# A change to a kernel

A Trainium2 kernel in raw Bass for eight cores. Each change is traced through the code before it is run; then its result is given, and at the end why.

## The inputs

From the reference program:

~~~python
D_MODEL = 1024
BATCH = 1
SEQ = 1024
DEPTH = 1
DEC_BATCH = 8
DEC_SEQ = 1
PAST_LEN = 8192
PAGE_SIZE = 128
CHUNK = 128
GM_HEADS = 8
GM_DIM = D_MODEL // 2 // GM_HEADS
GM_WIDTH = GM_HEADS * GM_DIM
N_HEADS = 8
KV_HEADS = 2
HEAD_DIM = 64
GROUP = N_HEADS // KV_HEADS
WINDOW = 128
ATT_BLOCK = 128
ROPE_THETA = 10000.0
Q_WIDTH = N_HEADS * HEAD_DIM
KV_WIDTH = KV_HEADS * HEAD_DIM
D_FF = 3 * D_MODEL
CONV_W = 3
EPS = 1e-6
IN_WIDTH = 2 * GM_WIDTH + Q_WIDTH + 2 * KV_WIDTH + 2 * D_MODEL
kernel_name = 'hybrid_gmlp_swa_sink_convffn_step'
_drawn_inputs = setup_inputs
def setup_inputs(seed: int = 0) -> dict:
    key = jax.random.key(seed)
    ks = jax.random.split(key, 24)
    f32 = jnp.float32
    w_buf = min(WINDOW, PAST_LEN)
    nrm = lambda k, shape, s: jax.random.normal(k, shape, f32) * s
    return {
        'x_prompt': nrm(ks[0], (BATCH, SEQ, D_MODEL), 1.0),
        'x_sample': nrm(ks[1], (DEC_BATCH, DEC_SEQ, D_MODEL), 1.0),
        'cache_swa_k': nrm(ks[2], (DEPTH, DEC_BATCH, w_buf, KV_HEADS, HEAD_DIM), 1.0),
        'cache_swa_v': nrm(ks[3], (DEPTH, DEC_BATCH, w_buf, KV_HEADS, HEAD_DIM), 1.0),
        'state_ffn_conv': nrm(ks[4], (DEPTH, DEC_BATCH, CONV_W - 1, 2 * D_FF), 1.0),
        'g_mix': 1.0 + nrm(ks[5], (DEPTH, D_MODEL), 0.05),
        'w_in': nrm(ks[6], (DEPTH, D_MODEL, IN_WIDTH), D_MODEL ** -0.5),
        'ln_v_g': 1.0 + nrm(ks[7], (DEPTH, GM_WIDTH), 0.05),
        'ln_v_b': nrm(ks[8], (DEPTH, GM_WIDTH), 0.02),
        'w_s': nrm(ks[9], (DEPTH, GM_HEADS, CHUNK, CHUNK), CHUNK ** -0.5),
        'b_s': 1.0 + nrm(ks[10], (DEPTH, GM_HEADS, CHUNK), 0.1),
        'sinks': nrm(ks[11], (DEPTH, N_HEADS), 0.5),
        'w_pa': nrm(ks[12], (DEPTH, GM_WIDTH, D_MODEL), GM_WIDTH ** -0.5),
        'w_pb': nrm(ks[13], (DEPTH, Q_WIDTH, D_MODEL), Q_WIDTH ** -0.5),
        'w_o': nrm(ks[14], (DEPTH, D_MODEL, D_MODEL), D_MODEL ** -0.5),
        'g_ffn': 1.0 + nrm(ks[15], (DEPTH, D_MODEL), 0.05),
        'w_up': nrm(ks[16], (DEPTH, D_MODEL, 2 * D_FF), D_MODEL ** -0.5),
        'conv_w': nrm(ks[17], (DEPTH, CONV_W, 2 * D_FF), CONV_W ** -0.5),
        'conv_b': nrm(ks[18], (DEPTH, 2 * D_FF), 0.02),
        'w_down': nrm(ks[19], (DEPTH, D_FF, D_MODEL), D_FF ** -0.5),
        'g_final': 1.0 + nrm(ks[20], (D_MODEL,), 0.05),
    }
def setup_inputs(seed=0):
    import zlib
    import numpy as np
    out = dict(_drawn_inputs(seed))
    spreads = {}
    factors = {'ln_v_b': 2.959, 'sinks': 8.0, 'conv_b': 3.944}
    for name, (base, spread) in spreads.items():
        noise = np.random.default_rng([zlib.crc32(name.encode()), seed]).standard_normal(out[name].shape)
        drawn = base * np.exp(spread * noise) if base else spread * noise
        out[name] = __import__('jax').numpy.asarray(drawn.astype(out[name].dtype))
    for name, factor in factors.items():
        out[name] = (out[name] * factor).astype(out[name].dtype)
    return out
~~~

## The kernel

This version passes the check below. Parts that the changes do not touch are left out, as marked.

~~~python
import numpy as np
import concourse.bass as bass
from concourse import mybir
F32 = mybir.dt.float32
F16 = mybir.dt.float16
ALU = mybir.AluOpType
ACT = mybir.ActivationFunctionType
AX = mybir.AxisListType
CORES = 8
P = 128
D = 1024
SEQ = 1024
HALO = 2
EX = HALO + 1
T = P + EX
S = T - 1
TP = P + HALO
TK = T + P
KT = D // P
GMW = 512
HEADS, KVH, HD = 8, 2, 64
GRP = HEADS // KVH
SCALE = HD ** -0.5
DFF = 3 * D
NPAIR = DFF // P
EPS = 1e-6
MASKED = -1.0e30
ER = EX * HEADS
CH = 2 * KT * P
NW = 7
NH = 6
W_UP, X_UP = 256.0, 16.0
# ... lines 33 to 47 stand in the diff
EARLY, MOST = 10, 2
LATE = 22
def build(nc, x_own, x_prev, w_all, cols, rope, eye, lnv, ws_t, ws_ex, bs_t, mask, mask_ex, sink_rows, sink_ex,
          k_cache, v_cache, conv_par, conv_state,
          y, k_prompt, v_prompt, gm_prompt, gm_sample, k_sample, v_sample, v_new, conv_new):
    def sb(name, shape, dt=F32):
        return nc.alloc_sbuf_tensor(name, shape, dt)
    def sem(name):
        return nc.alloc_semaphore(name)
    W = sb("W", [P, NW, CH])
    Wh, Wl = sb("Wh", [P, NH, CH], F16), sb("Wl", [P, NH, CH], F16)
    X = sb("X", [P, KT, T])
    H = sb("H", [P, KT, T])
    Hh, Hl = sb("Hh", [P, KT, T], F16), sb("Hl", [P, KT, T], F16)
    ssum = sb("ssum", [P, TK])
# ... lines 63 to 69 stand in the diff
    band, bandE = sb("band", [P, 2 * P]), sb("bandE", [ER, T + P])
    Qz, Pe = sb("Qz", [P, EX, HEADS]), sb("Pe", [ER, T + P])
    PTe, PTx = sb("PTe", [P, 2, ER]), sb("PTx", [EX, ER])
    Kc, Vc = sb("Kc", [P, P + 1]), sb("Vc", [P, P])
    snk, snE = sb("snk", [P, 2, HEADS]), sb("snE", [ER, 2])
    mx, nm, sm, es, ri = (sb(n, [P, KVH, GRP]) for n in ("mx", "nm", "sm", "es", "ri"))
    stE = sb("stE", [ER, 6])
    bst, mv, lnr = sb("bst", [P, 2, 6]), sb("mv", [P, 2, 2]), sb("lnr", [P, 3, 2])
    vn, vnE = sb("vn", [P, GMW]), sb("vnE", [EX, GMW])
    wsE = sb("wsE", [EX, HEADS, EX])
    YB = sb("YB", [P, GRP, T])
# ... lines 81 to 85 left out
    size = lambda *n: (4 * int(np.prod(n)) + 31) // 32 * 32
    at = lambda name, shape, offset, dt=F32: nc.alloc_sbuf_tensor_at(name, shape, dt, offset=offset)
    R_X = base
    Xp, MG = at("Xp", [P, KT, P], R_X), at("MG", [P, KT, T], R_X)
    R_H0 = R_X + size(KT, T)
    H0, sig, sq = at("H0", [P, KT, TK], R_H0), at("sig", [P, 2 * KT, T], R_H0), at("sq", [P, KT, T], R_H0)
    R_Q = R_H0 + size(2 * KT, T)
    Q, Qsw = at("Q", [P, GRP, T], R_Q), at("Qsw", [P, GRP, T], R_Q + size(GRP, T))
    H1 = at("H1", [P, KT, T], R_Q)
# ... lines 95 to 100 stand in the diff
    PT = at("PT", [P, KVH, 2, GRP * P], R_A + size(16, P))
    R_B = R_A + size(32, P)
    lnvb = at("lnvb", [P, 2, GMW], R_B)
    ws = at("ws", [P, HEADS, P], R_B + size(2, GMW))
    R_C = R_B + size(2, GMW) + size(HEADS, P)
    gvT, bs, U, YA = (at(n, [P, 4, T], R_C + i * size(4, T)) for i, n in enumerate(("gvT", "bs", "U", "YA")))
    MGh, MGl = (at(n, [P, KT, T], R_A + i * size(KT, T), F16) for i, n in enumerate(("MGh", "MGl")))
# ... lines 108 to 113 left out
    PS = nc.alloc_psum_tensor("PS", [P, 8, 512], F32)
    PH = PS[:, :, :].rearrange("p b (h c) -> p b h c", h=2)
    def half(b, h, c0=0, c1=T):
        return PS[:, b, 256 * h + c0:256 * h + c1]
    def blk(b):
        return slice(b * P, (b + 1) * P)
    rows_of = (slice(0, HD), slice(HD, P))
    w_in = [sem(f"w_in{i}") for i in range(NW)]
    x_in = [sem("x_in0"), sem("x_in1"), sem("x_in2")]
    cols_in, eye_in, rope_in, band_in, sink_in, cache_in = (
        sem("cols_in"), sem("eye_in"), sem("rope_in"), sem("band_in"), sem("sink_in"), sem("cache_in"))
    lnv_in, ws_in, bs_in, conv_in = sem("lnv_in"), sem("ws_in"), sem("bs_in"), sem("conv_in")
    stored = sem("stored")
    w0_in = sem("w0_in")
    hi_done, lo_done, w_used = sem("hi_done"), sem("lo_done"), sem("w_used")
# ... lines 129 to 134 stand in the diff
    qz_rdy, kc_rdy, s_done, masked, nm_done, esin_done, exp_done, es_done, pn_done, pt_done, pt_rdy, pv_done, yb_rdy = (
        sem("qz_rdy"), sem("kc_rdy"), sem("s_done"), sem("masked"), sem("nm_done"), sem("esin_done"), sem("exp_done"),
        sem("es_done"), sem("pn_done"), sem("pt_done"), sem("pt_rdy"), sem("pv_done"), sem("yb_rdy"))
    se_done, maskedE, nmE_done, expE_done, pnE_done, ptE_done, ptE_rdy, pvE_done, ybE_rdy = (
        sem("se_done"), sem("maskedE"), sem("nmE_done"), sem("expE_done"), sem("pnE_done"), sem("ptE_done"),
        sem("ptE_rdy"), sem("pvE_done"), sem("ybE_rdy"))
    gv_rdy, gvt_done, lnv_done, lns_done, vn_rdy, tri_done, mix_done, ya_mix, u_rdy, ya_rdy, y_hi, ys_rdy = (
        sem("gv_rdy"), sem("gvt_done"), sem("lnv_done"), sem("lns_done"), sem("vn_rdy"), sem("tri_done"),
        sem("mix_done"), sem("ya_mix"), sem("u_rdy"), sem("ya_rdy"),
        sem("y_hi"), sem("ys_rdy"))
    th_done, mb_done, ma_done, mg_rdy, mg_hi, ms_rdy, x1_rdy, h1_rdy = (
        sem("th_done"), sem("mb_done"), sem("ma_done"), sem("mg_rdy"), sem("mg_hi"), sem("ms_rdy"),
        sem("x1_rdy"), sem("h1_rdy"))
    z_dve, z_act, cs_done, c0_done, tap1_done, conv_done, gelu_done, gt_done, g_hi, g_rdy, cnew_done, cq_rdy = (
        sem("z_dve"), sem("z_act"), sem("cs_done"), sem("c0_done"), sem("tap1_done"), sem("conv_done"),
        sem("gelu_done"), sem("gt_done"), sem("g_hi"), sem("g_rdy"), sem("cnew_done"), sem("cq_rdy"))
# ... lines 151 to 160 left out
    assert all(c in part for c in range(C_PB, C_O))
# ... lines 162 to 166 left out
    def back(c):
        return BACK if c in part else 1.0
# ... lines 169 to 175 left out
    def _(sp):
        def load_w(c):
            if c >= NW:
                old = c - NW
                sp.wait_ge(*((lo_done, part[old] + 1) if old in part else (w_used, old + 1)))
            sp.dma_start(W[:, c % NW, :], w_all[c]).then_inc(w_in[c % NW], 16)
        def load_x(i):
            sp.dma_start(X[:, 4 * i:4 * i + 4, :], x_own[:, 4 * i:4 * i + 4, :]).then_inc(x_in[i], 16)
        load_x(0)
# ... lines 185 to 212 stand in the diff
        sp.wait_ge(v_ev, 1)
        sp.dma_start(v_prompt, Vt[:, 0:P]).then_inc(stored, 16)
        sp.wait_ge(kc_rdy, 1)
        sp.dma_start(k_sample, Kc[:, 1:P + 1]).then_inc(stored, 16)
        sp.wait_ge(cache_in, 32)
        sp.dma_start(v_sample, Vc[:, :]).then_inc(stored, 16)
        sp.wait_ge(v_rdy, 1)
        sp.dma_start(v_new, VE[EX - 1:EX, :]).then_inc(stored, 16)
        sp.wait_ge(vn_rdy, 2)
        sp.dma_start(gm_prompt, vn[:, :]).then_inc(stored, 16)
        sp.dma_start(gm_sample, vnE[EX - 1:EX, :]).then_inc(stored, 16)
        for c in range(20, CHUNKS):
            load_w(c)
        sp.wait_ge(cnew_done, NPAIR + 1)
        sp.dma_start(conv_new, cnew[:, :, :, :]).then_inc(stored, 16)
# ... lines 228 to 232 left out
    def _(act):
        A = nc.scalar.activation
        n_hi = [0]
        def split_hi(n=1, used=CHUNKS):
            for _ in range(min(n, room(used) - n_hi[0])):
                s = n_hi[0]
                c = SPLIT[s]
                act.wait_ge(w_in[c % NW], 16 * (c // NW + 1))
                if s >= NH:
                    act.wait_ge(w_used, SPLIT[s - NH] + 1)
                A(Wh[:, s % NH, :], W[:, c % NW, :], ACT.Copy, scale=W_UP).then_inc(hi_done, 1)
                n_hi[0] += 1
        def split_hi_until(c, used):
            split_hi(max(0, min(MOST, split_until(c) - n_hi[0])), used)
        def norm_root(n, c):
            act.wait_ge(v_done, n)
            A(root[:, c], var[:, c], ACT.Sqrt).then_inc(root_done, 1)
        def split_h(n):
            act.wait_ge(h_rdy, n)
            A(Hh[:, :, :], H[:, :, :], ACT.Copy, scale=X_UP).then_inc(h_hi, 1)
        act.dma_start(colsb[:, :, :], cols).then_inc(cols_in, 16)
        for i in range(2):
            act.wait_ge(x_in[i], 16)
            A(sq1[:, 4 * i:4 * i + 4, 0:T], X[:, 4 * i:4 * i + 4, :], ACT.Square).then_inc(sq_done, 1)
# ... lines 257 to 263 stand in the diff
            return last
# ... lines 265 to 295 stand in the diff
                .then_inc(th_done, 1)
        def probs(g):
            act.wait_ge(pt_done, g + 1)
            A(PT[:, g, :, :], PS[:, 1 + 2 * g:3 + 2 * g, :], ACT.Copy).then_inc(pt_rdy, 1)
        def attended(g):
# ... lines 301 to 321 stand in the diff
            split_hi(MERGE_SPLITS[i])
            act.wait_ge(mg_rdy, i + 1)
            A(MGh[:, 2 * i:2 * i + 2, :], MG[:, 2 * i:2 * i + 2, :], ACT.Copy, scale=X_UP * MERGED).then_inc(mg_hi, 1)
        for i in range(4):
            split_hi(O_HI_SPLITS[i])
            act.wait_ge(x1_rdy, i + 1)
            A(sq[:, 2 * i:2 * i + 2, 0:T], X[:, 2 * i:2 * i + 2, :], ACT.Square).then_inc(sq_done, 1)
# ... lines 329 to 332 left out
        def conv0(j):
            if j >= NCC:
                act.wait_ge(gt_done, j - NCC + 1)
            if j >= UNNORMED:
                act.wait_ge(w_used, C_UP + j + 1)
                A(z[:, j % NCC, :, :], PH[:, up_bank(j), :, 0:T], ACT.Copy, scale=back(C_UP + j)).then_inc(z_act, 1)
            act.wait_ge(*z_of(j))
            for s in range(2):
                last = A(cc[:, j % NCC, s, :], z[:, j % NCC, s, :], ACT.Identity, scale=cpar[:, j, s, 2:3],
                         bias=cpar[:, j, s, 3:4])
# ... lines 343 to 378 left out
    def _(dve):
        V = nc.vector
        TT, STT, TS = V.tensor_tensor, V.scalar_tensor_tensor, V.tensor_scalar
        link = Link(dve, dve_step)
        n_lo = [0]
        def split_lo(n=1, used=CHUNKS):
            for _ in range(min(n, room(used) - n_lo[0])):
                s = n_lo[0]
                dve.wait_ge(hi_done, s + 1)
                STT(Wl[:, s % NH, :], W[:, SPLIT[s] % NW, :], W_UP, Wh[:, s % NH, :], ALU.mult, ALU.subtract)\
                    .then_inc(lo_done, 1)
                n_lo[0] += 1
        def split_lo_until(c, used):
            split_lo(max(0, min(MOST, split_until(c) - n_lo[0])), used)
        def newton(v, s, t, out, steps_sem, steps):
            link(V.reciprocal(t, v))
            dve.wait_ge(steps_sem, steps)
            link(TT(t, t, s, ALU.mult))
            link(STT(s, s, -0.5, t, ALU.mult, ALU.mult))
            return STT(out, s, 1.5, t, ALU.add, ALU.mult)
        def norm_mean(n, c, bank):
            dve.wait_ge(stat_done, n)
            TS(var[:, c], PS[:, bank, c], 1.0 / D, EPS, ALU.mult, ALU.add).then_inc(v_done, 1)
        def norm_rstd(n, c):
            dve.wait_ge(v_done, n)
            newton(var[:, c], root[:, c], tmp[:, c], rstd[:, c], root_done, n).then_inc(rstd_rdy, 1)
            dve.wait_ge(rstd_rdy, n)
        def rstd_over(n):
            return rstd[:, 0:T].unsqueeze(1).broadcast_to([P, n, T])
        def split_h(n):
            dve.wait_ge(h_hi, n)
            STT(Hl[:, :, :], H[:, :, :], X_UP, Hh[:, :, :], ALU.mult, ALU.subtract).then_inc(hs_rdy, 1)
        def merged_lo(i):
            t = slice(2 * i, 2 * i + 2)
            dve.wait_ge(mg_hi, i + 1)
            STT(MGl[:, t, :], MG[:, t, :], X_UP * MERGED, MGh[:, t, :], ALU.mult, ALU.subtract).then_inc(ms_rdy, 1)
        V.memset(ones[:, :], 1.0).then_inc(ones_set, 1)
        link(V.memset(mv[:, :, :], 1.0))
# ... lines 417 to 474 stand in the diff
                                              accum_out=mx[:, g, r:r + 1])
            last.then_inc(masked, 1)
            dve.wait_ge(masked, g + 1)
# ... lines 478 to 483 stand in the diff
        link(V.tensor_reduce(stE[:, 0:1], Pe[:, :], AX.X, ALU.max))
        link(STT(stE[:, 1:2], stE[:, 0:1], -SCALE, snE[:, 0:1], ALU.mult, ALU.min))
        TT(stE[:, 2:3], stE[:, 1:2], snE[:, 1:2], ALU.add).then_inc(nmE_done, 1)
        for g in range(KVH):
            dve.wait_ge(exp_done, g + 1)
            dve.wait_ge(es_done, g + 1)
            link(TT(ri[:, g, :], sm[:, g, :], es[:, g, :], ALU.add))
            link(V.reciprocal(ri[:, g, :], ri[:, g, :]))
# ... lines 492 to 515 stand in the diff
        V.tensor_copy(PTx[:, :], PS[0:EX, 5, 2 * ER:3 * ER]).then_inc(ptE_rdy, 1)
        split_lo(GATE_LO_SPLITS[3])
        dve.wait_ge(pvE_done, 1)
        for g in range(KVH):
            last = V.tensor_copy(YB[rows_of[g], :, P:T],
                                 PS[rows_of[g], 2, 0:ER].rearrange("p (e h) -> p h e", h=HEADS)
# ... lines 522 to 539 stand in the diff
        TT(cq[:, :, :], cq[:, :, :], cnew[:, :, :, 0], ALU.add).then_inc(cq_rdy, 1)
        V.tensor_copy(cnew[:, :, :, 5], cst[:, :, :, 1]).then_inc(cnew_done, 1)
# ... lines 542 to 550 stand in the diff
            if i % 2 == 0:
                dve.wait_ge(w_used, C_PB + i // 2 + 1)
                dve.wait_ge(th_done, 2 + i)
            STT(MG[:, 2 * i:2 * i + 2, :], sig[:, 2 * i:2 * i + 2, :], 1.0, PH[:, i, :, 0:T], ALU.add, ALU.mult)\
                .then_inc(mb_done, 1)
        for i in range(2):
            split_lo(PA_SPLITS[i])
            dve.wait_ge(w_used, C_PA + i + 1)
# ... lines 559 to 633 left out
    def _(pe):
        MM = nc.tensor.matmul
        TR = nc.tensor.transpose
        def wait_w(c):
            pe.wait_ge(*((lo_done, part[c] + 1) if c in part else (w_in[c % NW], 16 * (c // NW + 1))))
        def whole(c, i, out, x, first, last):
            return MM(out, W[:, c % NW, blk(i)], x, start=first, stop=last)
        def parts(c, i, out, x_hi, x_lo, first, last):
            s = part[c] % NH
            MM(out, Wh[:, s, blk(i)], x_hi, start=first, stop=False)
            MM(out, Wh[:, s, blk(i)], x_lo, start=False, stop=False)
            return MM(out, Wl[:, s, blk(i)], x_hi, start=False, stop=last)
        def pair(c, bank, x, x_hi=None, x_lo=None, ready=None):
            wait_w(c)
            for h in range(2):
                for k in range(KT):
                    if ready and h == 0:
                        pe.wait_ge(*ready(k))
                    ends = k == 0, k == KT - 1
                    if c in part:
                        last = parts(c, h * KT + k, half(bank, h), x_hi[:, k, :], x_lo[:, k, :], *ends)
                    else:
                        last = whole(c, h * KT + k, half(bank, h), x(k), *ends)
# ... lines 657 to 717 stand in the diff
            pair(c, 6 + i % 2, own, Hh, Hl)
        def probs(g):
            pe.wait_ge(pn_done, g + 1)
            for kt in range(2):
                for r in range(GRP):
# ... lines 723 to 759 stand in the diff
                if i % 2 == 0:
                    wait_w(c)
                for h in range(2):
                    for k in range(4):
                        n = 8 * (i % 2) + 4 * h + k
                        ends = k == 0, k == 3
                        if c in part:
                            last = parts(c, n, half(b0 + i, h), x_hi[:, k, :], x_lo[:, k, :], *ends)
                        else:
# ... lines 769 to 778 stand in the diff
            if i == 1:
                pe.wait_ge(ms_rdy, 4)
            pair(C_O + i, i, lambda k: MG[:, k, :], MGh, MGl, (lambda k: (mg_rdy, k // 2 + 1)) if i == 0 else None)
        for j in range(NPAIR):
            if j >= 7:
                pe.wait_ge(*z_of(j - 7))
            if j < UNNORMED:
                pair(C_UP + j, up_bank(j), lambda k: H1[:, k, :], ready=(lambda k: (h1_rdy, k + 1)) if j == 0 else None)
            else:
                if j == UNNORMED:
                    pe.wait_ge(h_rdy, 2)
                if C_UP + j in part:
# ... lines 791 to 797 stand in the diff
                n = m * NPAIR + k
                c = C_DN + n // 16
                if m == 0:
                    pe.wait_ge(g_rdy, k + 1)
                ends = k == 0, k == NPAIR - 1
# ... lines 803 to 807 left out
        for m in range(0, KT, 2):
# ... lines 809 to 811 left out
            down(m, range(0, 16)).then_inc(w_used, 1)
            wait_w(c + 1)
            down(m + 1, range(0, 8))
            if m == 0:
                down(m, range(16, LATE))
                wait_w(c + 2)
                down(m + 1, range(8, LATE))
                down(m, range(LATE, NPAIR)).then_inc(w_used, 1)
                down(m + 1, range(LATE, NPAIR)).then_inc(w_used, 1)
            else:
# ... lines 822 to 828 stand in the diff
    block_cm.__exit__(None, None, None)
def tiles_of(w):
    K, N = w.shape
    return w.reshape(K // P, P, N // P, P).transpose(2, 1, 0, 3)
def chunks_of(tiles):
# ... lines 834 to 836 left out
def kernel(**inputs):
# ... lines 838 to 841 left out
    w_in = a["w_in"][0]
    o_q = 2 * GMW
    o_k = o_q + HEADS * HD
    o_v = o_k + KVH * HD
    o_ga = o_v + KVH * HD
    o_gb = o_ga + D
    head_order = [h for r in range(GRP) for h in (r, GRP + r)]
    rows_b = np.concatenate([np.arange(h * HD, (h + 1) * HD) for h in head_order])
# ... lines 850 to 856 stand in the diff
    cols = np.stack([a["g_mix"][0], a["g_ffn"][0], a["g_final"]]).reshape(3, KT, P).transpose(2, 0, 1)
    half = HD // 2
    inv = (10000.0 ** (-np.arange(half) / half)).astype(f)
    i = np.arange(P)
    w_s, b_s, sinks = a["w_s"][0], a["b_s"][0], a["sinks"][0]
    ws_ex = np.zeros((EX, HEADS, EX), f)
# ... lines 863 to 866 left out
    bs = np.concatenate([b_s, b_s[:, 0:HALO], b_s[:, 0:1]], axis=1)
# ... lines 868 to 887 left out
    for c in range(CORES):
        halo = xp[P * (c + 1):P * (c + 1) + HALO] if c < CORES - 1 else np.zeros((HALO, D), f)
        before = xp[P * (c - 1):P * c] if c else np.zeros((P, D), f)
        pos = np.concatenate([np.arange(P * c, P * c + TP), [8192], np.arange(P * (c - 1), P * c)]).astype(f)
        ang = (pos[:, None] * inv[None, :]).astype(f)
        cos = np.tile(np.cos(ang).astype(f).T, (4, 1))
        sin = np.sin(ang).astype(f).T
# ... lines 895 to 897 left out
        own = {
# ... lines 899 to 921 left out
    last = o[-1]
# ... lines 923 to 930 left out
~~~

## The check

Each version is built for the chip and then run in the instruction-level simulator with its race detector on. The run must end, and the outputs must be finite and agree with the reference within bounds. A version can fail by a data race, a semaphore race, a deadlock, NaN or inf, wrong values, a read of memory that it has not written, or a refusal by the build. The simulator fills memory that was never written with NaN and refuses most reads of bytes that still belong to an earlier tile.

## Change 1, to the kernel above

~~~diff
--- before.py
+++ after.py
@@ -33,15 +33,17 @@
 BACK = 1 / (W_UP * X_UP)
 MERGED = BACK / 2
 WARM_UP = 10
-C_Q, C_KV, C_GV, C_U, C_GB, C_GA = 0, 2, 3, 5, 7, 11
+C_Q, C_GV, C_KV, C_U, C_GB, C_GA = 0, 2, 4, 5, 7, 11
 C_PB, C_PA, C_O, C_UP, C_DN = 15, 17, 19, 23, 47
 CHUNKS = C_DN + 12
 NCC = 3
 UNNORMED = 3
 UP_WHOLE = (0, 1, 2, 5, 8, 10, 14, 17, 19, 21, 23)
-WHOLE = tuple(range(C_U)) + (C_U + 1, C_GB, C_O) + tuple(C_UP + j for j in UP_WHOLE)
+GATE_WHOLE = (3, 5, 7)
+WHOLE = tuple(range(C_KV)) + tuple(C_GB + i for i in GATE_WHOLE) + (C_O,) + tuple(C_UP + j for j in UP_WHOLE)
 SPLIT = [c for c in range(CHUNKS) if c not in WHOLE]
-GATE_HI_SPLITS, GATE_LO_SPLITS = (2, 2, 0, 2, 3, 1, 0, 0, 2), (2, 0, 3, 1, 1, 2, 2)
+GATE_HI_SPLITS = (1, 1, 1, 1, 1, 1, 1, 2)
+SOFTMAX_LO_SPLITS, GATE_LO_SPLITS = (1, 1, 0), (0, 1, 1, 1, 1, 1, 1)
 MERGE_SPLITS, PB_SPLITS, PA_SPLITS = (2, 0, 0, 0), (0, 1, 0, 0), (0, 0)
 O_HI_SPLITS, O_LO_SPLITS = (0, 0, 0, 1, 1), (1, 1, 0, 0, 1)
 UP_HI_LEAD, UP_LO_LEAD, DOWN_LEAD = 5, 4, 9
@@ -63,7 +65,7 @@
     var, root, tmp, rstd = sb("var", [P, TK]), sb("root", [P, TK]), sb("tmp", [P, TK]), sb("rstd", [P, TK])
     colsb = sb("colsb", [P, 3, KT])
     ident, ones, warm = sb("ident", [P, P]), sb("ones", [P, P]), sb("warm", [P, 1])
-    ropesb = sb("ropesb", [P, 2, TK])
+    ropesb, ropeq = sb("ropesb", [P, 2, TK]), sb("ropeq", [P, 2, T])
     K, Ksw = sb("K", [P, 2 * T]), sb("Ksw", [P, TK])
     Vt = sb("Vt", [P, TK])
     V2, VE = sb("V2", [P, 2, P]), sb("VE", [EX, P])
@@ -95,6 +97,8 @@
     R_S = R_Q + size(KT, T)
     YBh, YBl, YAh, YAl = (at(n, [P, 4, T], R_S + i * size(2, T), F16)
                           for i, n in enumerate(("YBh", "YBl", "YAh", "YAl")))
+    Hph, Hpl = (at(n, [P, KT, P], R_S + 64 + i * size(KT // 2, P), F16) for i, n in enumerate(("Hph", "Hpl")))
+    assert 64 + 2 * size(KT // 2, P) <= 4 * size(2, T)
     R_A = R_S + 4 * size(2, T)
     sq1 = at("sq1", [P, KT, TK], R_A)
     Pm = at("Pm", [P, KVH, GRP, 2 * P], R_A)
@@ -129,6 +133,8 @@
     ones_set, sq_done, ss_done, stat_done, v_done, root_done, h0_rdy, rstd_rdy, h_rdy, h_hi, hs_rdy = (
         sem("ones_set"), sem("sq_done"), sem("ss_done"), sem("stat_done"), sem("v_done"), sem("root_done"),
         sem("h0_rdy"), sem("rstd_rdy"), sem("h_rdy"), sem("h_hi"), sem("hs_rdy"))
+    gp_rdy, hp_rdy, hp_hi, hps_rdy, rq_rdy = (
+        sem("gp_rdy"), sem("hp_rdy"), sem("hp_hi"), sem("hps_rdy"), sem("rq_rdy"))
     q_cos, q_swap, q_rdy, k_cos, k_swap, k_rdy, v_ev, vt_done, v_rdy = (
         sem("q_cos"), sem("q_swap"), sem("q_rdy"), sem("k_cos"), sem("k_swap"), sem("k_rdy"), sem("v_ev"),
         sem("vt_done"), sem("v_rdy"))
@@ -185,28 +191,30 @@
         sp.dma_start(W[:, 0, 0:CH // 2], w_all[0, :, 0:CH // 2]).then_inc(w0_in, 16)
         load_x(1)
         sp.dma_start(W[:, 0, CH // 2:CH], w_all[0, :, CH // 2:CH]).then_inc(w_in[0], 16)
+        sp.dma_start(Xp[:, :, :], x_prev).then_inc(x_in[2], 16)
         load_w(1)
         load_w(2)
-        sp.dma_start(Xp[:, :, :], x_prev).then_inc(x_in[2], 16)
         sp.dma_start(ropesb[:, :, :], rope).then_inc(rope_in, 16)
+        load_w(3)
+        load_w(4)
         sp.dma_start(ident[:, :], eye).then_inc(eye_in, 16)
-        load_w(3)
+        load_w(5)
+        sp.dma_start(lnvb[:, :, :], lnv).then_inc(lnv_in, 16)
         for dst, src in ((band, mask), (bandE, mask_ex)):
             sp.dma_start(dst[:, :], src).then_inc(band_in, 16)
         sp.dma_start(snk[:, :, :], sink_rows).then_inc(sink_in, 16)
         sp.dma_start(snE[:, :], sink_ex).then_inc(sink_in, 16)
         sp.dma_start(Kc[:, 0:P], k_cache).then_inc(cache_in, 16)
         sp.dma_start(Vc[:, :], v_cache).then_inc(cache_in, 16)
-        load_w(4)
-        sp.dma_start(lnvb[:, :, :], lnv).then_inc(lnv_in, 16)
-        load_w(5)
+        load_w(6)
         sp.dma_start(ws[:, :, :], ws_t).then_inc(ws_in, 16)
         sp.dma_start(wsE[:, :, :], ws_ex).then_inc(ws_in, 16)
         sp.dma_start(bs[:, :, :], bs_t).then_inc(bs_in, 16)
-        load_w(6)
+        for c in range(7, 9):
+            load_w(c)
         sp.dma_start(cpar[:, :, :, :], conv_par).then_inc(conv_in, 16)
         sp.dma_start(cst[:, :, :, :], conv_state).then_inc(conv_in, 16)
-        for c in range(7, 20):
+        for c in range(9, 20):
             load_w(c)
         sp.wait_ge(k_rdy, 1)
         sp.dma_start(k_prompt, K[:, 0:P]).then_inc(stored, 16)
@@ -257,7 +265,12 @@
         norm_root(1, slice(0, T))
         act.wait_ge(x_in[2], 16)
         A(sq1[:, :, T:TK], Xp[:, :, :], ACT.Square).then_inc(sq_done, 1)
+        act.wait_ge(cols_in, 16)
+        for k in range(KT):
+            last = A(H0[:, k, T:TK], Xp[:, k, :], ACT.Copy, scale=colsb[:, 0, k:k + 1])
+        last.then_inc(gp_rdy, 1)
         norm_root(2, slice(T, TK))
+        split_h(1)
         def swap(dst, src_rows):
             for i in range(4):
                 last = A(dst(slice(32 * i, 32 * i + 32)), src_rows(slice(32 * (i ^ 1), 32 * (i ^ 1) + 32)), ACT.Copy)
@@ -265,31 +278,23 @@
         act.wait_ge(w_used, C_Q + 2)
         swap(lambda r: Qsw[r, :, :],
              lambda r: PH[r, 0:2, :, 0:T].rearrange("p b h c -> p (b h) c")).then_inc(q_swap, 1)
+        act.wait_ge(hp_rdy, 1)
+        A(Hph[:, :, :], H0[:, :, T:TK], ACT.Copy, scale=X_UP).then_inc(hp_hi, 1)
+        split_hi(2)
+        act.wait_ge(w_used, C_GV + 2)
+        A(gvT[:, :, :], PH[:, 4:6, :, 0:T].rearrange("p b h c -> p (b h) c"), ACT.Gelu_apprx_tanh).then_inc(gv_rdy, 1)
+        split_hi()
         act.wait_ge(w_used, C_KV + 1)
         swap(lambda r: Ksw[r, :], lambda r: PS[r, 2, 0:TK]).then_inc(k_swap, 1)
-        split_h(1)
+        A(Vt[:, :], PS[:, 3, 0:TK], ACT.Copy, scale=back(C_KV)).then_inc(v_ev, 1)
         split_hi()
-        act.wait_ge(w_used, C_GV + 2)
-        A(gvT[:, :, :], PH[:, 4:6, :, 0:T].rearrange("p b h c -> p (b h) c"), ACT.Gelu_apprx_tanh).then_inc(gv_rdy, 1)
-        for g in range(KVH):
-            act.wait_ge(nm_done, g + 1)
-            for r in range(GRP):
-                last = A(Pm[:, g, r, :], Pm[:, g, r, :], ACT.Exp, scale=SCALE, bias=nm[:, g, r:r + 1],
-                         accum_out=sm[:, g, r:r + 1])
-            last.then_inc(exp_done, 1)
-            act.wait_ge(esin_done, g + 1)
-            A(es[:, g, :], es[:, g, :], ACT.Exp).then_inc(es_done, 1)
-        act.wait_ge(nmE_done, 1)
-        A(Pe[:, :], Pe[:, :], ACT.Exp, scale=SCALE, bias=stE[:, 1:2], accum_out=stE[:, 3:4])
-        A(stE[:, 4:5], stE[:, 2:3], ACT.Exp).then_inc(expE_done, 1)
         for i in range(2):
             act.wait_ge(w_used, C_U + i + 1)
             A(U[:, 2 * i:2 * i + 2, :], PH[:, 6 + i, :, 0:T], ACT.Gelu_apprx_tanh, scale=back(C_U + i))\
                 .then_inc(u_rdy, 1)
-            if i == 0:
-                split_hi(GATE_HI_SPLITS[0])
         act.wait_ge(lnv_done, 1)
         A(lnr[:, 1, :], lnr[:, 0, :], ACT.Sqrt).then_inc(lns_done, 1)
+        split_hi()
         def gate(i):
             act.wait_ge(w_used, C_GB + i + 1)
             A(sig[:, 2 * i:2 * i + 2, :], PH[:, 6 + i % 2, :, 0:T], ACT.Tanh, scale=0.5 * back(C_GB + i))\
@@ -301,21 +306,36 @@
             act.wait_ge(pv_done, g + 1)
             r = rows_of[g]
             A(YB[r, :, 0:P], PS[r, g, :].rearrange("p (r t) -> p r t", r=GRP), ACT.Copy).then_inc(yb_rdy, 1)
-        for i in range(KT):
+        def softmax(g):
+            act.wait_ge(nm_done, g + 1)
+            for r in range(GRP):
+                last = A(Pm[:, g, r, :], Pm[:, g, r, :], ACT.Exp, scale=SCALE, bias=nm[:, g, r:r + 1],
+                         accum_out=sm[:, g, r:r + 1])
+            last.then_inc(exp_done, 1)
+            act.wait_ge(esin_done, g + 1)
+            A(es[:, g, :], es[:, g, :], ACT.Exp).then_inc(es_done, 1)
+        softmax(0)
+        gate(0)
+        softmax(1)
+        act.wait_ge(nmE_done, 1)
+        A(Pe[:, :], Pe[:, :], ACT.Exp, scale=SCALE, bias=stE[:, 1:2], accum_out=stE[:, 3:4])
+        A(stE[:, 4:5], stE[:, 2:3], ACT.Exp).then_inc(expE_done, 1)
+        split_hi(GATE_HI_SPLITS[0])
+        for i in range(1, KT):
             gate(i)
-            if i < KVH:
-                probs(i)
-            if i == 2:
+            if i <= KVH:
+                probs(i - 1)
+            if i == 3:
                 attended(0)
                 attended(1)
-            if i == 4:
+            if i == 5:
+                act.wait_ge(ya_rdy, 1)
+                A(YAh[:, :, :], YA[:, :, :], ACT.Copy, scale=X_UP).then_inc(y_hi, 1)
+            if i == 6:
                 act.wait_ge(yb_rdy, 2)
                 act.wait_ge(ybE_rdy, 1)
                 A(YBh[:, :, :], YB[:, :, :], ACT.Copy, scale=X_UP).then_inc(y_hi, 1)
-            if i == 6:
-                act.wait_ge(ya_rdy, 1)
-                A(YAh[:, :, :], YA[:, :, :], ACT.Copy, scale=X_UP).then_inc(y_hi, 1)
-            split_hi(GATE_HI_SPLITS[i + 1])
+            split_hi(GATE_HI_SPLITS[i])
         act.wait_ge(ones_set, 1)
         A(warm[:, :], ones[:, 0:1], ACT.Sqrt)
         for i in range(4):
@@ -417,58 +437,68 @@
         link(V.memset(lnr[:, :, :], 1.0))
         link(V.memset(Qz[:, :, :], 0.0))
         dve.wait_ge(cols_in, 16)
-        for k in range(KT):
-            if k % 4 == 0:
-                dve.wait_ge(x_in[k // 4], 16)
-            TS(H0[:, k, 0:T], X[:, k, :], colsb[:, 0, k:k + 1], None, ALU.mult).then_inc(h0_rdy, 1)
-        dve.wait_ge(sq_done, 2)
-        V.tensor_reduce(ssum[:, 0:T], sq1[:, :, 0:T].rearrange("p k t -> p t k"), AX.X, ALU.add).then_inc(ss_done, 1)
+        for i in range(2):
+            t = slice(4 * i, 4 * i + 4)
+            dve.wait_ge(x_in[i], 16)
+            TT(H0[:, t, 0:T], X[:, t, :], colsb[:, 0, t].unsqueeze(2).broadcast_to([P, 4, T]), ALU.mult)\
+                .then_inc(h0_rdy, 1)
         norm_mean(1, slice(0, T), 7)
         norm_rstd(1, slice(0, T))
-        dve.wait_ge(x_in[2], 16)
-        for k in range(KT):
-            TS(H0[:, k, T:TK], Xp[:, k, :], colsb[:, 0, k:k + 1], None, ALU.mult).then_inc(h0_rdy, 1)
-        dve.wait_ge(h0_rdy, KT)
+        dve.wait_ge(h0_rdy, 2)
         TT(H[:, :, :], H0[:, :, 0:T], rstd_over(KT), ALU.mult).then_inc(h_rdy, 1)
-        dve.wait_ge(sq_done, 3)
-        V.tensor_reduce(ssum[:, T:TK], sq1[:, :, T:TK].rearrange("p k t -> p t k"), AX.X, ALU.add).then_inc(ss_done, 1)
         norm_mean(2, slice(T, TK), 6)
         norm_rstd(2, slice(T, TK))
+        dve.wait_ge(gp_rdy, 1)
+        TT(H0[:, :, T:TK], H0[:, :, T:TK], rstd[:, T:TK].unsqueeze(1).broadcast_to([P, KT, P]), ALU.mult)\
+            .then_inc(hp_rdy, 1)
+        split_h(1)
         dve.wait_ge(rope_in, 16)
-        link(TT(ropesb[:, :, :], ropesb[:, :, :], rstd[:, :].unsqueeze(1).broadcast_to([P, 2, TK]), ALU.mult))
-        cos, sin = (ropesb[:, i:i + 1, 0:T].broadcast_to([P, GRP, T]) for i in range(2))
+        TT(ropeq[:, :, :], ropesb[:, :, 0:T], rstd_over(2), ALU.mult).then_inc(rq_rdy, 1)
+        dve.wait_ge(hp_rdy, 1)
+        dve.wait_ge(hp_hi, 1)
+        STT(Hpl[:, :, :], H0[:, :, T:TK], X_UP, Hph[:, :, :], ALU.mult, ALU.subtract).then_inc(hps_rdy, 1)
+        cos, sin = (ropeq[:, i:i + 1, :].broadcast_to([P, GRP, T]) for i in range(2))
+        dve.wait_ge(rq_rdy, 1)
         dve.wait_ge(q_swap, 1)
         TT(Q[:, :, :], PH[:, 0:2, :, 0:T].rearrange("p b h c -> p (b h) c"), cos, ALU.mult).then_inc(q_cos, 1)
         link(TT(Qsw[:, :, :], Qsw[:, :, :], sin, ALU.mult))
         dve.wait_ge(q_cos, 1)
         TT(Q[:, :, :], Q[:, :, :], Qsw[:, :, :], ALU.add).then_inc(q_rdy, 1)
-        dve.wait_ge(w_used, C_KV + 1)
-        TT(Vt[:, :], PS[:, 3, 0:TK], rstd[:, :], ALU.mult).then_inc(v_ev, 1)
-        dve.wait_ge(k_swap, 1)
-        TT(K[:, 0:TK], PS[:, 2, 0:TK], ropesb[:, 0, :], ALU.mult).then_inc(k_cos, 1)
-        link(TT(Ksw[:, :], Ksw[:, :], ropesb[:, 1, :], ALU.mult))
-        dve.wait_ge(k_cos, 1)
-        TT(K[:, 0:TK], K[:, 0:TK], Ksw[:, :], ALU.add).then_inc(k_rdy, 1)
         dve.wait_ge(q_rdy, 1)
         for g in range(KVH):
             last = V.tensor_copy(Qz[rows_of[g], :, GRP * g:GRP * g + GRP],
                                  Q[rows_of[g], :, P:T].rearrange("p r e -> p e r"))
         last.then_inc(qz_rdy, 1)
+        split_lo(2)
+        dve.wait_ge(k_swap, 1)
+        STT(K[:, 0:TK], PS[:, 2, 0:TK], back(C_KV), ropesb[:, 0, :], ALU.mult, ALU.mult).then_inc(k_cos, 1)
+        link(STT(Ksw[:, :], Ksw[:, :], back(C_KV), ropesb[:, 1, :], ALU.mult, ALU.mult))
+        dve.wait_ge(k_cos, 1)
+        TT(K[:, 0:TK], K[:, 0:TK], Ksw[:, :], ALU.add).then_inc(k_rdy, 1)
         dve.wait_ge(k_rdy, 1)
         dve.wait_ge(cache_in, 32)
         V.tensor_copy(Kc[:, P:P + 1], K[:, S:T]).then_inc(kc_rdy, 1)
-        split_h(1)
         split_lo()
-        dve.wait_ge(vt_done, 1)
-        V.tensor_copy(V2[:, :, :].rearrange("p a c -> p (a c)"), PS[:, 0, 0:2 * P])
-        V.tensor_copy(VE[:, :], PS[0:EX, 0, 2 * P:3 * P]).then_inc(v_rdy, 1)
+        dve.wait_ge(gvt_done, 1)
+        for i, (n, bank) in enumerate(((P, 0), (EX, 5))):
+            link(V.bn_stats(bst[0:n, i, :], PS[0:n, bank, :]))
+            link(V.bn_aggr(mv[0:n, i, :], bst[0:n, i, :]))
+        TS(lnr[:, 0, :], mv[:, :, 1], EPS, None, ALU.add).then_inc(lnv_done, 1)
+        split_lo()
+        dve.wait_ge(lnv_done, 1)
+        link(newton(lnr[:, 0, :], lnr[:, 1, :], lnr[:, 2, :], lnr[:, 2, :], lns_done, 1))
+        dve.wait_ge(lnv_in, 16)
+        for i, (n, bank, v) in enumerate(((P, 0, vn), (EX, 5, vnE))):
+            link(TS(v[:, :], PS[0:n, bank, :], mv[0:n, i, 0:1], lnr[0:n, 2, i:i + 1], ALU.subtract, ALU.mult))
+            link(TT(v[:, :], v[:, :], lnvb[0:n, 0, :], ALU.mult))
+            TT(v[:, :], v[:, :], lnvb[0:n, 1, :], ALU.add).then_inc(vn_rdy, 1)
         dve.wait_ge(sink_in, 32)
         link(TS(snk[:, 0, :], snk[:, 0, :], -1.0, None, ALU.mult))
         link(TS(snE[:, 0:1], snE[:, 0:1], -1.0, None, ALU.mult))
         dve.wait_ge(band_in, 32)
+        dve.wait_ge(s_done, 1)
         for g in range(KVH):
             heads = slice(GRP * g, GRP * g + GRP)
-            dve.wait_ge(s_done, g + 1)
             for r in range(GRP):
                 last = V.tensor_tensor_reduce(out=Pm[:, g, r, :], in0=PH[:, 1 + 2 * g + r // 2, r % 2, :],
                                               in1=band[:, :], scale=1.0, scalar=-3.0e38, op0=ALU.add, op1=ALU.max,
@@ -478,6 +508,10 @@
             STT(nm[:, g, :], mx[:, g, :], -SCALE, snk[:, 0, heads], ALU.mult, ALU.min).then_inc(nm_done, 1)
             dve.wait_ge(nm_done, g + 1)
             TT(es[:, g, :], nm[:, g, :], snk[:, 1, heads], ALU.add).then_inc(esin_done, 1)
+        split_lo(SOFTMAX_LO_SPLITS[0])
+        dve.wait_ge(vt_done, 1)
+        V.tensor_copy(V2[:, :, :].rearrange("p a c -> p (a c)"), PS[:, 0, 0:2 * P])
+        V.tensor_copy(VE[:, :], PS[0:EX, 0, 2 * P:3 * P]).then_inc(v_rdy, 1)
         dve.wait_ge(se_done, 1)
         TT(Pe[:, :], PS[0:ER, 5, 0:T + P], bandE[:, :], ALU.add).then_inc(maskedE, 1)
         dve.wait_ge(maskedE, 1)
@@ -492,24 +526,21 @@
             for r in range(GRP):
                 last = TS(Pm[:, g, r, :], Pm[:, g, r, :], ri[:, g, r:r + 1], None, ALU.mult)
             last.then_inc(pn_done, 1)
+            split_lo(SOFTMAX_LO_SPLITS[1 + g])
         dve.wait_ge(expE_done, 1)
         link(TT(stE[:, 5:6], stE[:, 3:4], stE[:, 4:5], ALU.add))
         link(V.reciprocal(stE[:, 5:6], stE[:, 5:6]))
         TS(Pe[:, :], Pe[:, :], stE[:, 5:6], None, ALU.mult).then_inc(pnE_done, 1)
-        dve.wait_ge(gvt_done, 1)
-        for i, (n, bank) in enumerate(((P, 0), (EX, 5))):
-            link(V.bn_stats(bst[0:n, i, :], PS[0:n, bank, :]))
-            link(V.bn_aggr(mv[0:n, i, :], bst[0:n, i, :]))
-        TS(lnr[:, 0, :], mv[:, :, 1], EPS, None, ALU.add).then_inc(lnv_done, 1)
         split_lo(GATE_LO_SPLITS[0])
-        dve.wait_ge(lnv_done, 1)
-        link(newton(lnr[:, 0, :], lnr[:, 1, :], lnr[:, 2, :], lnr[:, 2, :], lns_done, 1))
         split_lo(GATE_LO_SPLITS[1])
-        dve.wait_ge(lnv_in, 16)
-        for i, (n, bank, v) in enumerate(((P, 0, vn), (EX, 5, vnE))):
-            link(TS(v[:, :], PS[0:n, bank, :], mv[0:n, i, 0:1], lnr[0:n, 2, i:i + 1], ALU.subtract, ALU.mult))
-            link(TT(v[:, :], v[:, :], lnvb[0:n, 0, :], ALU.mult))
-            TT(v[:, :], v[:, :], lnvb[0:n, 1, :], ALU.add).then_inc(vn_rdy, 1)
+        dve.wait_ge(bs_in, 16)
+        dve.wait_ge(mix_done, 1)
+        TT(YA[:, :, 0:P], PS[:, 3, :].rearrange("p (a t) -> p a t", a=4), bs[:, :, 0:P], ALU.add)
+        TT(YA[:, :, P:T], PS[:, 4, 0:4 * EX].rearrange("p (a t) -> p a t", a=4), bs[:, :, P:T], ALU.add)\
+            .then_inc(ya_mix, 1)
+        dve.wait_ge(ya_mix, 1)
+        dve.wait_ge(u_rdy, 2)
+        TT(YA[:, :, :], YA[:, :, :], U[:, :, :], ALU.mult).then_inc(ya_rdy, 1)
         split_lo(GATE_LO_SPLITS[2])
         dve.wait_ge(ptE_done, 1)
         V.tensor_copy(PTe[:, :, :].rearrange("p a r -> p (a r)"), PS[:, 5, 0:2 * ER])
@@ -522,18 +553,6 @@
                                  [:, GRP * g:GRP * g + GRP, :])
         last.then_inc(ybE_rdy, 1)
         split_lo(GATE_LO_SPLITS[4])
-        dve.wait_ge(bs_in, 16)
-        dve.wait_ge(mix_done, 1)
-        for e in range(2):
-            r = rows_of[e]
-            TT(YA[r, :, 0:P], PS[r, 3:5, :].rearrange("p b (a e t) -> p (b a) e t", a=2, e=2)[:, :, e, :],
-               bs[r, :, 0:P], ALU.add)
-            last = TT(YA[r, :, P:T], PS[r, 5, 0:8 * EX].rearrange("p (a e t) -> p a e t", a=4, e=2)[:, :, e, :],
-                      bs[r, :, P:T], ALU.add)
-        last.then_inc(ya_mix, 1)
-        dve.wait_ge(ya_mix, 1)
-        dve.wait_ge(u_rdy, 2)
-        TT(YA[:, :, :], YA[:, :, :], U[:, :, :], ALU.mult).then_inc(ya_rdy, 1)
         dve.wait_ge(conv_in, 32)
         link(TT(cq[:, :, :], cpar[:, :, :, 0], cst[:, :, :, 0], ALU.mult))
         link(TT(cnew[:, :, :, 0], cpar[:, :, :, 1], cst[:, :, :, 1], ALU.mult))
@@ -542,9 +561,9 @@
         def branch_lo(i, whole, hi, lo):
             dve.wait_ge(y_hi, i + 1)
             STT(lo[:, :, :], whole[:, :, :], X_UP, hi[:, :, :], ALU.mult, ALU.subtract).then_inc(ys_rdy, 1)
-        branch_lo(0, YB, YBh, YBl)
+        branch_lo(0, YA, YAh, YAl)
         split_lo(GATE_LO_SPLITS[5])
-        branch_lo(1, YA, YAh, YAl)
+        branch_lo(1, YB, YBh, YBl)
         split_lo(GATE_LO_SPLITS[6])
         for i in range(4):
             split_lo(PB_SPLITS[i])
@@ -657,61 +676,60 @@
             last.then_inc(w_used, 1)
         own = lambda k: H[:, k, :]
         gained = lambda k: H0[:, k, 0:T]
+        def squares(n, ks, bank, c):
+            for k in ks:
+                last = MM(PS[:, bank, c], ones[:, :], sq1[:, k, c], start=k == 0, stop=k == KT - 1)
+            if KT - 1 in ks:
+                last.then_inc(stat_done, 1)
         pe.wait_ge(ones_set, 1)
         for _ in range(WARM_UP):
             MM(PS[:, 5, 0:P], ones[:, :], ones[:, :], start=True, stop=True)
+        pe.wait_ge(sq_done, 1)
+        squares(1, range(0, 4), 7, slice(0, T))
+        pe.wait_ge(sq_done, 2)
+        squares(1, range(4, KT), 7, slice(0, T))
         pe.wait_ge(w0_in, 16)
         for h in range(2):
             if h:
                 wait_w(C_Q)
             for k in range(KT):
-                pe.wait_ge(h0_rdy, k + 1)
+                pe.wait_ge(h0_rdy, k // 4 + 1)
                 last = whole(C_Q, h * KT + k, half(0, h), gained(k), k == 0, k == KT - 1)
         last.then_inc(w_used, 1)
-        pe.wait_ge(ss_done, 1)
-        MM(PS[:, 7, 0:T], ones[:, :], ssum[:, 0:T], start=True, stop=True).then_inc(stat_done, 1)
+        pe.wait_ge(sq_done, 3)
+        squares(2, range(KT), 6, slice(T, TK))
         pair(C_Q + 1, 1, gained)
-        wait_w(C_KV)
-        for first_k, c in ((1, slice(0, T)), (KT + 1, slice(T, TK))):
-            for h in range(2):
-                for k in range(KT):
-                    pe.wait_ge(h0_rdy, first_k + k)
-                    last = whole(C_KV, h * KT + k, PS[:, 2 + h, c], H0[:, k, c], k == 0, k == KT - 1)
-                if first_k > 1 and h == 0:
-                    pe.wait_ge(ss_done, 2)
-                    MM(PS[:, 6, T:TK], ones[:, :], ssum[:, T:TK], start=True, stop=True).then_inc(stat_done, 1)
-        last.then_inc(w_used, 1)
         pe.wait_ge(h_rdy, 1)
         for i in range(2):
             pair(C_GV + i, 4 + i, own)
+        wait_w(C_KV)
+        pe.wait_ge(hs_rdy, 1)
+        for h in range(2):
+            for k in range(KT):
+                parts(C_KV, h * KT + k, PS[:, 2 + h, 0:T], Hh[:, k, :], Hl[:, k, :], k == 0, k == KT - 1)
+        pe.wait_ge(hps_rdy, 1)
+        for h in range(2):
+            for k in range(KT):
+                last = parts(C_KV, h * KT + k, PS[:, 2 + h, T:TK], Hph[:, k, :], Hpl[:, k, :], k == 0, k == KT - 1)
+        last.then_inc(w_used, 1)
+        pe.wait_ge(v_done, 2)
+        pair(C_U, 6, own, Hh, Hl)
         pe.wait_ge(eye_in, 16)
+        pe.wait_ge(q_rdy, 1)
+        pe.wait_ge(gv_rdy, 1)
+        for a in range(4):
+            TR(PS[:, 0, blk(a)], gvT[:, a, 0:P], ident[:, :])
+        for a in range(4):
+            last = TR(PS[0:EX, 5, blk(a)], gvT[:, a, P:T], ident[:, :])
+        last.then_inc(gvt_done, 1)
+        pair(C_U + 1, 7, own, Hh, Hl)
+        pe.wait_ge(k_rdy, 1)
         pe.wait_ge(v_ev, 1)
-        pe.wait_ge(q_rdy, 1)
-        TR(PS[:, 0, blk(0)], Vt[:, 0:P], ident[:, :])
-        TR(PS[:, 0, blk(1)], Vt[:, T:TK], ident[:, :])
-        TR(PS[0:EX, 0, blk(2)], Vt[:, P:T], ident[:, :]).then_inc(vt_done, 1)
-        pe.wait_ge(k_rdy, 1)
-        for g in range(KVH):
-            if g == 1:
-                pe.wait_ge(gv_rdy, 1)
-            for r in range(GRP):
+        for r in range(GRP):
+            for g in range(KVH):
                 last = MM(PH[:, 1 + 2 * g + r // 2, r % 2, :], Q[rows_of[g], r, 0:P],
                           K[rows_of[g], :].rearrange("p (a c) -> p a c", a=2)[:, :, 0:P], start=True, stop=True)
-            last.then_inc(s_done, 1)
-        pe.wait_ge(qz_rdy, 1)
-        pe.wait_ge(kc_rdy, 1)
-        qz = Qz[:, :, :].rearrange("p e h -> p (e h)")
-        MM(PS[0:ER, 5, 0:T], qz, K[:, 0:T], start=True, stop=True)
-        MM(PS[0:ER, 5, T:T + P], qz, Kc[:, 0:P], start=True, stop=True).then_inc(se_done, 1)
-        pe.wait_ge(hs_rdy, 1)
-        for i in range(2):
-            pair(C_U + i, 6 + i, own, Hh, Hl)
-        pe.wait_ge(v_rdy, 1)
-        pe.wait_ge(maskedE, 1)
-        for a in range(4):
-            TR(PS[:, 0, blk(a)], gvT[:, a, 0:P], ident[:, :])
-            last = TR(PS[0:EX, 5, blk(a)], gvT[:, a, P:T], ident[:, :])
-        last.then_inc(gvt_done, 1)
+        last.then_inc(s_done, 1)
         def gate(i):
             c = C_GB + i
             pe.wait_ge(*((u_rdy, i + 1) if i < 2 else (th_done, i - 1)))
@@ -723,37 +741,49 @@
                     last = TR(PS[:, 1 + 2 * g + kt, blk(r)], Pm[:, g, r, blk(kt)], ident[:, :])
             last.then_inc(pt_done, 1)
         gate(0)
+        pe.wait_ge(vn_rdy, 2)
+        TR(PS[:, 0, blk(0)], Vt[:, 0:P], ident[:, :])
+        TR(PS[:, 0, blk(1)], Vt[:, T:TK], ident[:, :])
+        TR(PS[0:EX, 0, blk(2)], Vt[:, P:T], ident[:, :]).then_inc(vt_done, 1)
+        pe.wait_ge(qz_rdy, 1)
+        pe.wait_ge(kc_rdy, 1)
+        qz = Qz[:, :, :].rearrange("p e h -> p (e h)")
+        MM(PS[0:ER, 5, 0:T], qz, K[:, 0:T], start=True, stop=True)
+        MM(PS[0:ER, 5, T:T + P], qz, Kc[:, 0:P], start=True, stop=True).then_inc(se_done, 1)
+        gate(1)
         probs(0)
-        gate(1)
+        gate(2)
         probs(1)
-        gate(2)
-        for g in range(KVH):
-            pe.wait_ge(pt_rdy, g + 1)
-            if g == 0:
-                pe.wait_ge(vn_rdy, 1)
-            for kt in range(2):
-                last = MM(PS[:, g, :], V2[:, kt, :], PT[:, g, kt, :], start=kt == 0, stop=kt == 1)
-            last.then_inc(pv_done, 1)
         gate(3)
+        pe.wait_ge(pt_rdy, 2)
+        pe.wait_ge(v_rdy, 1)
+        for kt in range(2):
+            for g in range(KVH):
+                last = MM(PS[rows_of[g], g, :], V2[:, kt, HD * g:HD * g + HD], PT[:, g, kt, :],
+                          start=kt == 0, stop=kt == 1)
+        last.then_inc(pv_done, 2)
+        pe.wait_ge(tri_done, 1)
+        for a in range(4):
+            for e in range(2):
+                MM(PS[rows_of[e], 3, blk(a)], vn[:, HD * (2 * a + e):HD * (2 * a + e) + HD], ws[:, 2 * a + e, :],
+                   start=True, stop=True)
+        for a in range(4):
+            for e in range(2):
+                last = MM(PS[rows_of[e], 4, EX * a:EX * a + EX], vnE[:, HD * (2 * a + e):HD * (2 * a + e) + HD],
+                          wsE[:, 2 * a + e, :], start=True, stop=True)
+        last.then_inc(mix_done, 1)
+        gate(4)
         pe.wait_ge(pnE_done, 1)
-        pe.wait_ge(vn_rdy, 2)
         TR(PS[:, 5, 0:ER], Pe[:, 0:P], ident[0:ER, 0:ER])
         TR(PS[:, 5, ER:2 * ER], Pe[:, T:T + P], ident[0:ER, 0:ER])
         TR(PS[0:EX, 5, 2 * ER:3 * ER], Pe[:, P:T], ident[0:ER, 0:ER]).then_inc(ptE_done, 1)
-        gate(4)
+        gate(5)
         pe.wait_ge(ptE_rdy, 1)
         MM(PS[:, 2, 0:ER], V2[:, 0, :], PTe[:, 0, :], start=True, stop=False)
         MM(PS[:, 2, 0:ER], Vc[:, :], PTe[:, 1, :], start=False, stop=False)
         MM(PS[:, 2, 0:ER], VE[:, :], PTx[:, :], start=False, stop=True).then_inc(pvE_done, 1)
-        pe.wait_ge(tri_done, 1)
-        for a in range(4):
-            MM(PS[:, 3 + a // 2, 256 * (a % 2):256 * (a % 2) + 256], vn[:, blk(a)],
-               ws[:, 2 * a:2 * a + 2, :].rearrange("p h t -> p (h t)"), start=True, stop=True)
-            last = MM(PS[:, 5, 2 * EX * a:2 * EX * (a + 1)], vnE[:, blk(a)],
-                      wsE[:, 2 * a:2 * a + 2, :].rearrange("p h t -> p (h t)"), start=True, stop=True)
-        last.then_inc(mix_done, 1)
-        for i in range(5, KT):
-            gate(i)
+        gate(6)
+        gate(7)
         def branch(c0, b0, x, x_hi, x_lo):
             for i in range(4):
                 c = c0 + i // 2
@@ -769,10 +799,8 @@
                             last = whole(c, n, half(b0 + i, h), x[:, k, :], *ends)
                 if i % 2:
                     last.then_inc(w_used, 1)
-        pe.wait_ge(ys_rdy, 1)
-        pe.wait_ge(ya_mix, 1)
+        pe.wait_ge(ys_rdy, 2)
         branch(C_PB, 0, YB, YBh, YBl)
-        pe.wait_ge(ys_rdy, 2)
         pe.wait_ge(th_done, KT)
         branch(C_PA, 4, YA, YAh, YAl)
         for i in range(4):
@@ -791,7 +819,7 @@
                     pe.wait_ge(hs_rdy, 2)
                 pair(C_UP + j, up_bank(j), own, Hh, Hl)
             if j == 0:
-                pe.wait_ge(ss_done, 3)
+                pe.wait_ge(ss_done, 1)
                 MM(PS[:, 7, 0:T], ones[:, :], ssum[:, 0:T], start=True, stop=True).then_inc(stat_done, 1)
         def down(m, ks):
             for k in ks:
@@ -822,7 +850,7 @@
                 down(m, range(16, NPAIR)).then_inc(w_used, 1)
                 wait_w(c + 2)
                 down(m + 1, range(8, NPAIR)).then_inc(w_used, 1)
-        pe.wait_ge(ss_done, 4)
+        pe.wait_ge(ss_done, 2)
         MM(PS[:, 0, 0:T], ones[:, :], ssum[:, 0:T], start=True, stop=False)
         pe.wait_ge(sq_done, 3 + 4 + KT)
         MM(PS[:, 0, 0:T], ones[:, :], sq[:, KT - 1, :], start=False, stop=True).then_inc(stat_done, 1)
@@ -850,7 +878,7 @@
     up = tiles_of(a["w_up"][0])
     up = np.stack([up[:NPAIR], up[NPAIR:]], axis=1).reshape(2 * NPAIR, P, KT, P)
     w_all = np.concatenate([chunks_of(t) for t in (
-        tiles_of(w_in[:, o_q:o_k][:, rows_b]), tiles_of(w_in[:, o_k:o_ga]), tiles_of(w_in[:, GMW:2 * GMW]),
+        tiles_of(w_in[:, o_q:o_k][:, rows_b]), tiles_of(w_in[:, GMW:2 * GMW]), tiles_of(w_in[:, o_k:o_ga]),
         tiles_of(w_in[:, 0:GMW]), tiles_of(w_in[:, o_gb:]), tiles_of(w_in[:, o_ga:o_gb]),
         tiles_of(a["w_pb"][0][rows_b]), tiles_of(a["w_pa"][0]), tiles_of(a["w_o"][0]), up,
         tiles_of(a["w_down"][0]))], axis=0)
~~~

### Trace

1. Hunks in order.
   - Constants: `C_GV, C_KV` swap to 2 and 4. WHOLE becomes 0-3, 10, 12, 14, 19 and the up set. Split tables are rewritten.
   - Buffers: `ropeq`, `Hph`, `Hpl`. Five semaphores are added.
   - SP: `x_prev` and the loads are reordered.
   - ACT: gain of Xp, Hph, Vt eviction; softmax is interleaved with the gates.
   - DVE: broadcast gain, normed `H0[T:TK]`, layer norm before softmax, mix before attention.
   - PE: squares summed by matmul, split KV, column tiles for PV and mix, new gate order, `ys_rdy` 2, `ss_done` 1 and 2.
   - Host: `w_all` order.

2. Does the host order match the constants? Pieces are now q (0,1), v gate (2,3), kv (4), u (5,6). PE's `w_used` order is C_Q, C_GV, C_KV, C_U, so the count equals chunk + 1 throughout.

3. Do the Hph bytes clash? size(512 words) is 2048, so Hph and Hpl cover R_S+64 to R_S+4160, inside 4224. Qsw ends at R_Q+2112+2096 = R_Q+4208, 16 bytes past R_S = R_Q+4192. The 64 offset clears it. YAh and YBh come later; PE has read Hph/Hpl by `w_used` 5, which precedes the gates. `sq1` (8288 bytes at R_A) overlaps Pm and 96 bytes of PT. Its PE readers precede `s_done`, for which DVE waits before writing Pm.

4. Opening chain. ACT issues sq_done 1, 2, 3; PE's squares give stat_done 1 (bank 7, 0:T) and 2 (bank 6, 131:259). DVE reads both, and `pe.wait_ge(v_done, 2)` stands before U reuses banks 6 and 7. `start=k == 0` in the second square call is false for k=4..7, so the sum continues. H0 increments twice and PE asks `k // 4 + 1`: 1 for k=0..3, 2 for k=4..7. Closed.

5. Who writes each new operand first? `H0[T:TK]` is written by ACT (`gp_rdy`) and scaled by DVE (`hp_rdy`). ACT reads it after `hp_rdy`, and DVE after `hp_hi`. `ropeq` is guarded by `rq_rdy`. K and V now come from normalised inputs, so rope without rstd is right, and `back(C_KV)` removes 4096 since chunk 4 is split. Q keeps unnormed H0 and takes rstd in `ropeq`. Values agree.

6. KV groups: each of banks 2 and 3 completes 0:T before a second `start` on T:TK. The Trainium skill's PSUM page says that start clears bits over the bank, not data; the first group is finished, so its data stays.

7. PSUM handovers.
   - gvT transposes to banks 0 and 5 follow `q_rdy` and `gv_rdy`.
   - Scores use banks 1,2 (g=0) and 3,4 (g=1), after `k_rdy`, `v_ev`, `q_rdy`, `gv_rdy`. The two row tiles alternate in different banks, so the page's rule on row tiles is kept.
   - Vt goes to bank 0 after `vn_rdy` 2; Se to bank 5 after the same wait.
   - PV: g=0 in bank 0, partitions 0:64; g=1 in bank 1, 64:128, after `v_rdy` and `pt_rdy` 2.
   - Mix uses banks 3 and 4, freed by `pt_rdy` 2. Row-e output holds head 2a+e, matching the old selection.
   - PB needs banks 0-3: `ys_rdy` 2 follows both branch copies, hence the mix read and the attention reads. PA's 4-7 follow that and `th_done` 8.
   `then_inc(pv_done, 2)` lands with the last matmul; matmuls complete in order, so both `attended` waits are sound.

8. Split schedule. SPLIT: s0-5 = 4,5,6,7,8,9; s6=11, s7=13, s8-11 = 15-18, s12-14 = 20-22, s15=26.
   - First: ACT makes s0,s1 before the GV gelu; DVE's `split_lo(2)` follows Q. KV (lo 1) and U0 (lo 2) run. s2 feeds U1, s3 gate 0, s4 gate 1 through `SOFTMAX_LO_SPLITS[0]`, s5 gate 2.
   - Middle: s6 (chunk 11) asks w_used 5 and load 11, which asks lo_done 1. Its lo half is `GATE_LO_SPLITS[1]`, before `mix_done`; gate 4 asks lo 7. No cycle.
   - Later: s8 asks w_used 7 and load 15 (lo 5); s10 asks load 17 (w_used 11); s11 asks load 18 (lo 7). DVE's s7-s11 follow ACT's i=2..6. At i=7 ACT makes s12 and s13; load 21 asks w_used 15, which gate 7 gives.

9. Interleaving of softmax: ACT does softmax(0), gate(0), softmax(1), the extra rows, then s5. DVE finishes nm_done 2 and nmE_done before waiting for exp_done, and its lo s5 waits only for that ACT split. PE's gate(1) wants lo 5, done before. `vt_done` comes before gate(1) on PE. No cycle.

10. MERGE_SPLITS is unchanged at (2,0,0,0), so totals need care. ACT's earlier count was 1 + 12 = 13; now 5 + 9 = 14. At the first merge ACT therefore makes s14 (chunk 22) and s15 (chunk 26), unless `room(CHUNKS)` caps it; that definition is left out. Load 26 replaces chunk 19, which is whole, so SP waits for w_used 20. That is C_O's first pair, which needs mg_rdy up to 4.
    ACT has not yet issued mg_hi at that point. If DVE calls `merged_lo` (a wait on mg_hi) before its fourth mg_rdy, ACT, SP, PE and DVE form a ring. If all four mg_rdy come first, C_O's whole pair runs from MG alone, w_used 20 arrives, and ACT goes on late. The DVE lines after `dve.wait_ge(w_used, C_PA + i + 1)` are left out. The printed PE line puts `ms_rdy` 4 only before the second C_O pair and lets the first follow mg_rdy piecewise, so a lo half is not needed before mg_rdy 4. No cycle is shown.

11. Beyond it: s16 (chunk 27) asks load 27 (lo 13) and w_used 18; s17 (chunk 29) asks load 29 (lo 15) and w_used 19. DVE lo stands at 12, plus one in PB and then the O splits, so these are reachable. `ss_done` 1 and 2 match the two reduces removed from DVE, and stat_done stays at four.

12. Operand legality: ACT Copy with a `[128,1]` scale is a permitted pointer scale by the ScalarE page. The new DVE instructions read at most one PSUM tensor. PV outputs start at partitions 0 and 64.

13. Weighing: no race, unwritten read or wrong value appears on the printed lines. The riskiest new access is s15's early wait on load 26, closed by C_O's first pair needing only mg_rdy; if hidden DVE lines interleave `merged_lo`, the failure would be a deadlock. The forecast is a pass, with that doubt.

Verdict before the run: it passes the check (chance of passing: 66 in 100).

### Result

The version passed the check. It also gave the right result on a Trainium2 chip.

## Why change 1 passed

A near version failed with a data race:

~~~text
RaceCondition: Single-core race (core 0)
WRITE(Hph_61) without proper synchronization with prior op WRITE(Qsw_55) which is Activation instruction #16, but this WRITE is only synchronized with Activation instructions through #14.
Prior Instruction I-258 : ACT Activation wait:S[w_used]>=2 out=[dt.float32@Qsw_55_set:[[524, 32], [1, 524]]] in=[dt.float32@PS_set+131072:[[4096, 32], [256, 4], [1, 131]], 0, 1, 0] func=ActivationFunctionType.Copy 
Current Instruction I-263 : ACT Activation wait:S[hp_rdy]>=1 out=[dt.float16@Hph_61_set:[[1024, 128], [1, 1024]]] in=[dt.float32@H0_51_set+131:[[2072, 128], [259, 8], [1, 128]], 0, 16, 0] func=ActivationFunctionType.Copy  update:S[hp_hi]++1
~~~

From that version to this one (the hunks that bear on the fault; 2 others are left out):

~~~diff
--- before.py
+++ after.py
@@ -98,6 +98,6 @@
     YBh, YBl, YAh, YAl = (at(n, [P, 4, T], R_S + i * size(2, T), F16)
                           for i, n in enumerate(("YBh", "YBl", "YAh", "YAl")))
-    Hph, Hpl = at("Hph", [P, KT, P], R_S, F16), at("Hpl", [P, KT, P], R_S + size(KT // 2, P), F16)
-    assert 2 * size(KT // 2, P) <= 4 * size(2, T)
+    Hph, Hpl = (at(n, [P, KT, P], R_S + 64 + i * size(KT // 2, P), F16) for i, n in enumerate(("Hph", "Hpl")))
+    assert 64 + 2 * size(KT // 2, P) <= 4 * size(2, T)
     R_A = R_S + 4 * size(2, T)
     sq1 = at("sq1", [P, KT, TK], R_A)
~~~

The change could most easily break where the new `Hph` is laid over old space. `Qsw` starts at R_Q+2112 and holds 4·131·4 = 2096 bytes, so it ends at R_Q+4208. R_S is R_Q+4192, so `Qsw` runs 16 bytes into it.

The near version placed `Hph` at `R_S`. The message names exactly this pair: the first swap write into `Qsw` (#16) and the `Hph` write that waits for `hp_rdy`. That wait does not cover the swap: DVE gives `hp_rdy` after `root_done` and `gp_rdy`, and takes `q_swap` only later. The ACT work it covers ends at #14, likely `norm_root(2, ...)`. In the printed order DVE waits for `hp_hi` before `q_swap`, so its read of `Qsw` comes after the `Hph` write and would find those 16 bytes overwritten.

The passing line `R_S + 64 + i * size(KT // 2, P)` starts `Hph` 48 bytes past the end of `Qsw`. The two buffers then end at R_S+4160, inside the 4224 that the assert allows. With no shared byte, no ordering is needed.

The deciding rule comes from the message: two writes to the same bytes need synchronisation even when both are ACT instructions. The extents come from the code. The near version on a chip: not run. The other two hunks are not printed, and the message names only this pair of writes.

The trace in hindsight. Step 3 decided it: it computed the 16-byte overrun and said "The 64 offset clears it", which is the near version's fault exactly.

One false phrase, in step 13: "C_O's first pair needing only mg_rdy". `pair` also calls `wait_w(c)`, so it needs chunk 19's load too; the conclusion stands. Step 13 also named s15's early wait as the riskiest access, while the near run failed at the address closed in step 3.

The other recounts hold: 8288 bytes of `sq1` with 96 over `PT`, SPLIT s0 to s17, 14 high splits, `lo_done` at 12.

Step 10 rested on left-out lines (`room`, the DVE merge). The pass shows no deadlock there, though not whether `room` caps s15.

To carry over. When a new buffer is overlaid at a region's base, compute the end of every older tensor below it: one that runs past the base needs an offset, or semaphore edges or explicit drains that put the new write after the older tensor's last write and last read, even between two instructions of one engine.
